# A change to a kernel

A Trainium2 kernel in Tile. Each change is traced through the code before it is run; then its result is given, and at the end why.

## The inputs

From the reference program:

~~~python
D_MODEL = 2048
BATCH = 1
SEQ = 512
DEPTH = 1
HEAD_DIM = 64
MIX_WIDTH = D_MODEL
SWA_WIDTH = 3 * MIX_WIDTH // 8
SWA_HEADS = SWA_WIDTH // HEAD_DIM
SWA_KV_HEADS = SWA_HEADS // 3
SWA_GROUP = SWA_HEADS // SWA_KV_HEADS
WINDOW = 128
SWA_BLOCK = 128
REL_BUCKETS = 32
REL_MAX_DIST = 128
GLA_WIDTH = 3 * MIX_WIDTH // 8
GLA_HEADS = 4
GLA_DV = GLA_WIDTH // GLA_HEADS
GLA_DK = GLA_DV // 2
GLA_LOWRANK = 16
GLA_CHUNK = 64
GATE_NORMALIZER = 16.0
GATE_LOG_MIN = -1.0
SB_WIDTH = MIX_WIDTH - SWA_WIDTH - GLA_WIDTH
SB_HEADS = SB_WIDTH // HEAD_DIM
SB_BLOCK = 128
D_FF = 4 * D_MODEL
RMS_EPS = 1e-6
NEG_INF = -1e30
PROJ_SIZES = (
    SWA_WIDTH, SWA_KV_HEADS * HEAD_DIM, SWA_KV_HEADS * HEAD_DIM,
    GLA_HEADS * GLA_DK, GLA_HEADS * GLA_DK, GLA_WIDTH, GLA_WIDTH, GLA_LOWRANK,
    SB_WIDTH, SB_WIDTH, SB_WIDTH,
)
PROJ_WIDTH = sum(PROJ_SIZES)
kernel_name = 'hybrid_swa_gla_stickbreak_block'
_drawn_inputs = setup_inputs
def setup_inputs(seed: int = 0) -> dict:
    key = jax.random.key(seed)
    ks = jax.random.split(key, 15)
    f32 = jnp.float32
    def nrm(k, shape, scale):
        return jax.random.normal(k, shape, f32) * scale
    def gain(k, shape):
        return 1.0 + 0.05 * jax.random.normal(k, shape, f32)
    return {
        'x': nrm(ks[0], (BATCH, SEQ, D_MODEL), 1.0),
        'norm_mix': gain(ks[1], (DEPTH, D_MODEL)),
        'w_in': nrm(ks[2], (DEPTH, D_MODEL, PROJ_WIDTH), D_MODEL ** -0.5),
        'swa_sinks': nrm(ks[3], (DEPTH, SWA_HEADS), 0.5),
        'rel_bias': nrm(ks[4], (REL_BUCKETS, SWA_HEADS), 0.5),
        'gla_gate_w': nrm(ks[5], (DEPTH, GLA_LOWRANK, GLA_HEADS * GLA_DK), GLA_LOWRANK ** -0.5),
        'gla_gate_b': nrm(ks[6], (DEPTH, GLA_HEADS * GLA_DK), 0.1),
        'gla_norm': gain(ks[7], (DEPTH, GLA_DV)),
        'swa_out_norm': gain(ks[8], (DEPTH, SWA_WIDTH)),
        'sb_out_norm': gain(ks[9], (DEPTH, SB_WIDTH)),
        'w_out': nrm(ks[10], (DEPTH, MIX_WIDTH, D_MODEL), MIX_WIDTH ** -0.5),
        'norm_mlp': gain(ks[11], (DEPTH, D_MODEL)),
        'w_mlp_in': nrm(ks[12], (DEPTH, D_MODEL, D_FF), D_MODEL ** -0.5),
        'w_mlp_out': nrm(ks[13], (DEPTH, D_FF, D_MODEL), D_FF ** -0.5),
        'norm_final': gain(ks[14], (D_MODEL,)),
    }
def setup_inputs(seed=0):
    import zlib
    import numpy as np
    out = dict(_drawn_inputs(seed))
    spreads = {}
    factors = {'swa_sinks': 5.782,
     'gla_gate_b': 4.081,
     'gla_norm': 10.212,
     'sb_out_norm': 7.697,
     'swa_out_norm': 4.263,
     'norm_mlp': 2.99}
    for name, (base, spread) in spreads.items():
        noise = np.random.default_rng([zlib.crc32(name.encode()), seed]).standard_normal(out[name].shape)
        drawn = base * np.exp(spread * noise) if base else spread * noise
        out[name] = __import__('jax').numpy.asarray(drawn.astype(out[name].dtype))
    for name, factor in factors.items():
        out[name] = (out[name] * factor).astype(out[name].dtype)
    return out
~~~

## The kernel

This version passes the check below.

~~~python
import math
from contextlib import ExitStack, nullcontext
import numpy as np
import concourse.bass as bass
import concourse.tile as tile
from concourse import mybir
from concourse._compat import with_exitstack
F32 = mybir.dt.float32
F32R = mybir.dt.float32r
BF16 = mybir.dt.bfloat16
I32 = mybir.dt.int32
AF = mybir.ActivationFunctionType
ALU = mybir.AluOpType
AX = mybir.AxisListType
P = 128
SEQ = 512
NT = SEQ // P
DM = 2048
DFF = 8192
HD = 64
SWA_H = 12
SWA_KV = 4
GLA_H = 4
DK = 96
DV = 192
LR = 16
SB_H = 8
EPS = 1e-6
NEG = -1e30
O_AQ, O_AK, O_AV = 0, 768, 1024
O_BQ, O_BK, O_BV, O_BR, O_LR = 1280, 1664, 2048, 2816, 3584
O_CQ, O_CK, O_CV = 3600, 4112, 4624
def host_constants():
    f = np.float32
    c = np.zeros((P, 4 * P + 2), f)
    i = np.arange(P)
    same = (i[:, None] // 64) == (i[None, :] // 64)
    c[:, 0:P] = np.eye(P, dtype=f)
    c[:, P : 2 * P] = ((i[:, None] <= i[None, :]) & same).astype(f)
    c[:, 2 * P : 3 * P] = ((i[:, None] > i[None, :]) & same).astype(f)
    c[:, 3 * P] = i < 64
    c[:, 3 * P + 1] = i >= 64
    c[:, 3 * P + 2 :] = np.where(i[None, :] >= i[:, None], f(NEG), f(0))
    dist = 255 - np.arange(384)
    inside = (dist >= 0) & (dist < 128)
    d = np.clip(dist, 0, 127)
    ratio = np.log(np.maximum(d, 1).astype(f) / f(16)) / f(math.log(128 / 16))
    large = np.minimum(16 + (ratio * f(16)).astype(np.int32), 31)
    bucket = np.where(d < 16, d, large)
    oh = np.zeros((33, 384), f)
    oh[bucket[inside], np.nonzero(inside)[0]] = 1
    oh[32] = np.where(inside, f(0), f(NEG))
    return c, oh
@with_exitstack
def trunk(ctx, tc, x, norm_mix, w_in, sinks, rel_bias, gate_w, gate_b, gla_norm,
          swa_norm, sb_norm, w_out, norm_mlp, w1, w2, norm_final, hconst, honehot, out):
    nc = tc.nc
    V, S, G, T = nc.vector, nc.scalar, nc.gpsimd, nc.tensor
    S.preload_act_table_set("natural_log_exp_and_others")
    cst = ctx.enter_context(tc.tile_pool(name="cst", bufs=1))
    wp = ctx.enter_context(tc.tile_pool(name="wp", bufs=2))
    tp4 = ctx.enter_context(tc.tile_pool(name="tp4", bufs=4))
    sm = ctx.enter_context(tc.tile_pool(name="sm", bufs=4))
    dp = ctx.enter_context(tc.tile_pool(name="dp", bufs=1, space=bass.MemoryType.DRAM))
    pg = ctx.enter_context(tc.tile_pool(name="pg", bufs=4, space=bass.MemoryType.PSUM))
    pz = ctx.enter_context(tc.tile_pool(name="pz", bufs=4, space=bass.MemoryType.PSUM))
    def bcast(src, n, parts=P):
        return src.rearrange("(o n) -> o n", o=1).broadcast_to([parts, n])
    ident = cst.tile([P, P], F32, name="ident")
    nc.sync.dma_start(ident, hconst[:, 0:P])
    mhalf = cst.tile([P, 4], F32, name="mhalf")
    V.memset(mhalf, -0.5)
    def rsqrt_mean(ss, n, width):
        v = sm.tile([P, n], F32, tag=f"v{n}", name="v")
        V.tensor_scalar(out=v, in0=ss, scalar1=1.0 / width, scalar2=EPS, op0=ALU.mult, op1=ALU.add)
        r = sm.tile([P, n], F32, tag=f"r{n}", name="r")
        G.tensor_tensor(out=r, in0=v, in1=mhalf[:, :n], op=ALU.pow)
        return r
    def split_psum(ps_ap, hi_ap, lo_ap):
        S.activation(hi_ap, ps_ap, AF.Copy)
        V.tensor_tensor(out=lo_ap, in0=ps_ap, in1=hi_ap.bitcast(F32), op=ALU.subtract)
    BANKS = {"z": 2, "o": 2}
    USE = {"tp": "o", "rps": "o", "bps": "o", "z": "z", "wtp": "o", "oC": "o", "lps": "o", "gate": "z", "bcum": "z",
           "blater": "z", "gtp": "o", "sp": "o", "dsp": "z", "oB": "o", "ptp": "o", "oA": "o"}
    def pbank(name):
        tag = USE[name]
        return pz.tile([P, 512], F32, tag=tag, name=name, bufs=BANKS[tag])
    def weights(segs, first=True):
        parts = []
        with tc.high_priority() if first else nullcontext():
            raw = wp.tile([P, 4, 512], F32, tag="raw", name="raw", bufs=2)
            c = 0
            for ap in segs:
                w = ap.shape[1]
                nc.sync.dma_start(raw[:, :, c : c + w], ap.rearrange("(k p) n -> p k n", p=P))
                c += w
            for half in range(2):
                part = raw[:, 2 * half : 2 * half + 2]
                hi = wp.tile([P, 2, 512], F32R, tag="whi", name="whi", bufs=3)
                lo = wp.tile([P, 2, 512], F32R, tag="wlo", name="wlo", bufs=3)
                S.activation(hi, part, AF.Copy)
                V.tensor_tensor(out=lo, in0=part, in1=hi.bitcast(F32), op=ALU.subtract)
                parts.append((hi, lo))
        return parts
    def products(ps, stat, mov, first, last):
        (sh, sl), (mh, ml) = stat, mov
        T.matmul(ps, lhsT=sh, rhs=mh, start=first, stop=False)
        T.matmul(ps, lhsT=sh, rhs=ml, start=False, stop=False)
        T.matmul(ps, lhsT=sl, rhs=mh, start=False, stop=last)
    def gemm_block(groups, acts, orient, evac, ahead=None):
        banks = []
        ng = len(groups)
        for gi, segs in enumerate(groups):
            wt = ahead(gi) if ahead else weights(segs)
            ah, al = acts[gi]
            for j in range(4):
                if gi == 0:
                    banks.append(pg.tile([P, 512], F32, tag="acc", name="acc"))
                js = slice(j * P, (j + 1) * P)
                for k in range(4):
                    wh, wl = wt[k // 2]
                    kk = k % 2
                    first = gi == 0 and k == 0
                    last = gi == ng - 1 and k == 3
                    if orient == "A":
                        products(banks[j], (ah[:, k, js], al[:, k, js]), (wh[:, kk], wl[:, kk]), first, last)
                    else:
                        products(banks[j], (wh[:, kk, js], wl[:, kk, js]), (ah[:, k], al[:, k]), first, last)
                if gi == ng - 1:
                    evac(j, banks[j])
    ph1 = ExitStack()
    hp = ph1.enter_context(tc.tile_pool(name="hp", bufs=4, side="right"))
    p0 = ph1.enter_context(tc.tile_pool(name="p0", bufs=1))
    ps = ph1.enter_context(tc.tile_pool(name="ps", bufs=1))
    p1 = ph1.enter_context(tc.tile_pool(name="p1", bufs=1))
    def new_h(name):
        return (hp.tile([P, 4, 512], F32R, tag="hh", name=name + "h"),
                hp.tile([P, 4, 512], F32R, tag="hl", name=name + "l"))
    def t4k(name, shape):
        return tp4.tile(list(shape), F32, tag="t", name=name)
    def sa(name, shape=(P, 512), dt=F32):
        return ps.tile(list(shape), dt, tag="sa", name=name, bufs=6)
    def sb(name, shape=(P, 384), dt=F32):
        return p0.tile(list(shape), dt, tag="sb", name=name, bufs=6)
    def own(tag, bufs, name, shape=(P, 512), dt=F32):
        pool = ps if tag in ("raw2", "qkh", "v", "bias") else p0 if tag == "bqk" else p1
        return pool.tile(list(shape), dt, tag=tag, name=name, bufs=bufs)
    def raw2(name):
        return own("raw2", 3, name)
    def qkh(name, shape=(P, 512), dt=F32):
        return own("qkh", 6, name, shape, dt)
    def stage(name):
        return own("stage", 3, name)
    def values(name):
        return own("v", 2, name, (P, NT, HD))
    def junk():
        return tp4.tile([P, 512], BF16, tag="junk", name="junk", bufs=2)
    def kgroups(cols):
        return [[w_in[g * 512 : (g + 1) * 512, a:b] for a, b in cols] for g in range(4)]
    gT = cst.tile([P, 16], F32, name="gT")
    nc.sync.dma_start(gT, norm_mix)
    hT = [new_h(f"hT{q}") for q in range(4)]
    ssq = sm.tile([P, NT, 4], F32, tag="ssq", name="ssq")
    cv_groups = kgroups([(O_CV, O_CV + 512)])
    cv_weights = {}
    for q in range(4):
        xs = []
        for t in range(NT):
            xt = [raw2] * 3 + [qkh] * 6 + [stage] * 3 + [sa] * 4
            xt = xt[4 * q + t]("xt")
            nc.sync.dma_start(xt, x[t * P : (t + 1) * P, q * 512 : (q + 1) * 512])
            xs.append(xt)
        if q < 2:
            cv_weights[q] = weights(cv_groups[q], False)
        for a in range(4):
            tp = pbank("tp")
            for t in range(NT):
                T.transpose(out=tp[:, t * P : (t + 1) * P], in_=xs[t][:, a * P : (a + 1) * P], identity=ident)
            g = gT[:, 4 * q + a : 4 * q + a + 1]
            S.activation(hT[q][0][:, a], tp, AF.Copy, scale=g)
            V.scalar_tensor_tensor(out=hT[q][1][:, a], in0=tp, scalar=g, in1=hT[q][0][:, a].bitcast(F32),
                                   op0=ALU.mult, op1=ALU.subtract)
        for t in range(NT):
            S.activation(junk(), xs[t], AF.Square, accum_out=ssq[:, t, q : q + 1])
    ss4 = sm.tile([P, NT], F32, tag="ss4", name="ss4")
    V.reduce_sum(ss4, ssq, axis=AX.X)
    rt = cst.tile([P, NT], F32, name="rt")
    V.tensor_copy(rt, rsqrt_mean(ss4, NT, DM))
    R = p1.tile([P, SEQ], F32, name="R")
    ones = p1.tile([P, P], F32, name="ones")
    V.memset(ones, 1.0)
    def spread_rows():
        rp_ = pbank("rps")
        for t in range(NT):
            diag = sb("diag", (P, P))
            V.tensor_scalar_mul(diag, ident, rt[:, t : t + 1])
            T.matmul(rp_[:, t * P : (t + 1) * P], lhsT=ones, rhs=diag, start=True, stop=True)
        V.tensor_copy(R, rp_)
    dmix = {k: dp.tile([SEQ, w], F32, name=f"dmix{k}") for k, w in ((1536, 512), (0, 512), (512, 256), (768, 256), (1024, 512))}
    ev = [0]
    def scale_out(dst, src, scale):
        ev[0] += 1
        if ev[0] % 2:
            S.activation(dst, src, AF.Copy, scale=scale)
        else:
            V.tensor_scalar_mul(dst, src, scale)
    def copy_out(dst, src):
        ev[0] += 1
        if ev[0] % 2:
            S.copy(dst, src)
        else:
            V.tensor_copy(dst, src)
    def ev_rows(dst):
        def f(j, ps):
            tl = stage("rows")
            scale_out(tl, ps, rt[:, j : j + 1])
            nc.sync.dma_start(dst(j), tl)
        return f
    def ev_cols(dst):
        def f(j, ps):
            tl = stage("cols")
            V.tensor_tensor(out=tl, in0=ps, in1=R, op=ALU.mult)
            nc.sync.dma_start(dst[j], tl)
        return f
    def pipeline(items, stages, between=None):
        state = [dict() for _ in items]
        for step in range(len(items) + len(stages) - 1):
            if between and step in between:
                between[step]()
            for si in range(len(stages) - 1, -1, -1):
                k = step - si
                if 0 <= k < len(items):
                    stages[si](state[k], *items[k])
    QS = HD ** -0.5
    dcv = dp.tile([SEQ, 512], F32, name="dcv")
    dcq, dck = ([dp.tile([P, SEQ], F32, name=f"{n}{j}") for j in range(4)] for n in ("dcq", "dck"))
    def cv_ahead(gi):
        return cv_weights[gi] if gi in cv_weights else weights(cv_groups[gi])
    gemm_block(cv_groups, hT, "A", ev_rows(lambda j: dcv[j * P : (j + 1) * P]), cv_ahead)
    spread_rows()
    con = p1.tile([P, 2 * P + 2], F32, name="con")
    nc.sync.dma_start(con, hconst[:, P : 3 * P + 2])
    tri = con[:, 0:P]
    later = con[:, P : 2 * P]
    ind = con[:, 2 * P : 2 * P + 2]
    negf = sb("negf", (P, P))
    nc.sync.dma_start(negf, hconst[:, 3 * P + 2 :])
    identb = p0.tile([P, P], BF16, name="identb")
    negb = p0.tile([P, P], BF16, name="negb")
    V.tensor_copy(identb, ident)
    V.tensor_copy(negb, negf)
    sinkb = ps.tile([P, SWA_H], F32, name="sinkb")
    nc.sync.dma_start(sinkb, bcast(sinks, SWA_H))
    ggla = p1.tile([P, DV], F32, name="ggla")
    nc.sync.dma_start(ggla, bcast(gla_norm, DV))
    gw2 = p1.tile([33, 384], F32, name="gw2")
    nc.sync.dma_start(gw2[0:16], gate_w)
    nc.sync.dma_start(gw2[16:32], gate_w)
    nc.sync.dma_start(gw2[32:33], gate_b.rearrange("(o n) -> o n", o=1))
    rb = p1.tile([33, SWA_H], F32, name="rb")
    nc.sync.dma_start(rb[0:32], rel_bias)
    V.memset(rb[32:33], 1.0)
    oh = sa("oh", (33, 384))
    nc.sync.dma_start(oh, honehot)
    bps = pbank("bps")
    T.matmul(bps[:SWA_H, :384], lhsT=rb, rhs=oh, start=True, stop=True)
    bv_sb = sa("bv_sb", (SWA_H, 384))
    V.tensor_copy(bv_sb, bps[:SWA_H, :384])
    bdram = dp.tile([SWA_H, P, 384], F32, name="bdram")
    nc.sync.dma_start(bdram, bv_sb.rearrange("h (o c) -> h o c", o=1).broadcast_to([SWA_H, P, 384]))
    gemm_block(kgroups([(O_CQ, O_CQ + 512)]), hT, "W", ev_cols(dcq))
    gemm_block(kgroups([(O_CK, O_CK + 512)]), hT, "W", ev_cols(dck))
    def twice(src):
        raw = raw2("raw2")
        for u in range(2):
            nc.sync.dma_start(raw[u * HD : (u + 1) * HD], src)
        return raw
    def split_q(raw):
        qh = qkh("qh", dt=F32R)
        S.activation(qh, raw, AF.Copy, scale=QS)
        hi = slice(HD, P)
        V.scalar_tensor_tensor(out=qh[hi], in0=raw[hi], scalar=QS, in1=qh[hi].bitcast(F32),
                               op0=ALU.mult, op1=ALU.subtract)
        return qh
    def split_k(raw):
        kh = qkh("kh", dt=F32R)
        kl = qkh("kl", (HD, 512), F32R)
        S.activation(kh, raw, AF.Copy)
        V.tensor_tensor(out=kl, in0=raw[:HD], in1=kh[:HD].bitcast(F32), op=ALU.subtract)
        return kh, kl
    def qk(z, qh, qs, k, ks, last=True):
        kh, kl = k
        T.matmul(z, lhsT=qh[:, qs], rhs=kh[:, ks], start=True, stop=False, skip_group_check=True)
        T.matmul(z, lhsT=qh[:HD, qs], rhs=kl[:, ks], start=False, stop=last, skip_group_check=True)
    hd, oC = {}, {}
    oc = [t4k("oc", (P, 2, 512)) for _ in range(2)]
    def sb_load(st, h, i):
        if i == 0:
            rows = slice(h % 2 * HD, h % 2 * HD + HD)
            v = values("cv")
            hd[h] = [twice(dcq[h // 2][rows]), twice(dck[h // 2][rows]), v]
            nc.sync.dma_start(v, dcv[:, h * HD : (h + 1) * HD].rearrange("(j p) d -> p j d", p=P))
    def sb_split(st, h, i):
        if i == 0:
            q, k, v = hd[h]
            hd[h] = split_q(q), split_k(k), v
    def sb_logits(st, h, i):
        n = (i + 1) * P
        m = max(n, 256)
        z = st["z"] = pbank("z")
        qh, k, _ = hd[h]
        qk(z[:, :m], qh, slice(i * P, n), k, slice(0, m), False)
        T.matmul(z[:, i * P : n], lhsT=identb, rhs=negb, start=False, stop=True, skip_group_check=True)
        e = st["e"] = sa("e")
        S.activation(e[:, :n], z[:, :n], AF.Abs)
        S.activation(e[:, :n], e[:, :n], AF.Exp, scale=-1.0)
        S.activation(e[:, :n], e[:, :n], AF.Ln, bias=1.0)
    def sb_weights(st, h, i):
        n = (i + 1) * P
        z, e = st["z"], st["e"]
        V.scalar_tensor_tensor(out=e[:, :n], in0=z[:, :n], scalar=0.0, in1=e[:, :n], op0=ALU.max, op1=ALU.add)
        c = st["c"] = sa("c")
        rev = slice(n - 1, None, -1)
        V.tensor_tensor_scan(out=c[:, rev], data0=e[:, rev], data1=e[:, rev],
                             initial=0.0, op0=ALU.add, op1=ALU.bypass)
        V.tensor_tensor(out=c[:, :n], in0=z[:, :n], in1=c[:, :n], op=ALU.subtract)
        S.activation(c[:, :n], c[:, :n], AF.Exp)
    def sb_transpose(st, h, i):
        n = (i + 1) * P
        tp = pbank("wtp")
        for j in range(i + 1):
            T.transpose(out=tp[:, j * P : (j + 1) * P], in_=st["c"][:, j * P : (j + 1) * P], identity=ident)
        wT = st["wT"] = sa("wT")
        copy_out(wT[:, :n], tp[:, :n])
    def sb_values(st, h, i):
        u = h % 2
        if i == 0 and u == 0:
            oC[h // 2] = pbank("oC")
        o = oC[h // 2]
        c = i * P + u * HD
        for j in range(i + 1):
            T.matmul(o[:, c : c + HD], lhsT=st["wT"][:, j * P : (j + 1) * P], rhs=hd[h][2][:, j],
                     start=(i == 0 and u == 0 and j == 0), stop=(i == NT - 1 and u == 1 and j == i),
                     skip_group_check=True)
        if u == 1 and i == NT - 1:
            for a in range(2):
                copy_out(oc[a][:, :, h // 2 * P : (h // 2 + 1) * P],
                         o[:, a * 256 : (a + 1) * 256].rearrange("p (i c) -> p i c", i=2))
    pipeline([(h, i) for h in range(SB_H) for i in range(NT)],
             [sb_load, sb_split, sb_logits, sb_weights, sb_transpose, sb_values])
    gsb = sa("gsb")
    nc.sync.dma_start(gsb, bcast(sb_norm, 512))
    ss = sm.tile([P, NT], F32, tag="ss4", name="ss4")
    for i in range(NT):
        S.activation(junk(), oc[i // 2][:, i % 2], AF.Square, accum_out=ss[:, i : i + 1])
    r = rsqrt_mean(ss, NT, 512)
    for i in range(NT):
        o = oc[i // 2][:, i % 2]
        V.scalar_tensor_tensor(out=o, in0=o, scalar=r[:, i : i + 1], in1=gsb, op0=ALU.mult, op1=ALU.mult)
        nc.sync.dma_start(dmix[1536][i * P : (i + 1) * P], o)
    dsil = [dp.tile([P, 768], F32, name=f"dsil{t}") for t in range(NT)]
    dav = dp.tile([SEQ, 256], F32, name="dav")
    def silu_rows(j, ps, c0):
        n = ps.shape[1]
        b, e = own("bqk", 3, "br", (P, 384))[:, :n], own("bv", 3, "sil", (P, 384))[:, :n]
        V.tensor_scalar_mul(b, ps, rt[:, j : j + 1])
        S.activation(e, b, AF.Abs)
        S.activation(e, e, AF.Exp, scale=-1.0)
        S.activation(e, e, AF.Ln, bias=1.0)
        V.scalar_tensor_tensor(out=e, in0=b, scalar=0.0, in1=e, op0=ALU.min, op1=ALU.subtract)
        S.activation(e, e, AF.Exp)
        V.tensor_tensor(out=e, in0=b, in1=e, op=ALU.mult)
        nc.sync.dma_start(dsil[j][:, c0 : c0 + n], e)
    def ev_avr(j, ps):
        a = own("avst", 1, "av", (P, 256))
        S.activation(a, ps[:, :256], AF.Copy, scale=rt[:, j : j + 1])
        nc.sync.dma_start(dav[j * P : (j + 1) * P], a)
        silu_rows(j, ps[:, 256:], 0)
    gemm_block(kgroups([(O_AV, O_AV + 256), (O_BR, O_BR + 256)]), hT, "A", ev_avr)
    def ev_br(j, ps):
        for u in range(2):
            silu_rows(j, ps[:, u * 256 : (u + 1) * 256], 256 + u * 256)
    gemm_block(kgroups([(O_BR + 256, O_BR + 768)]), hT, "A", ev_br)
    lraw = sa("lraw", (P, 16, LR))
    nc.sync.dma_start(lraw, w_in[:, O_LR : O_LR + LR].rearrange("(k p) n -> p k n", p=P))
    lsp = sa("lsp", (P, 16, 2 * LR), F32R)
    S.activation(lsp[:, :, 0:LR], lraw, AF.Copy)
    V.tensor_tensor(out=lsp[:, :, LR:], in0=lraw, in1=lsp[:, :, 0:LR].bitcast(F32), op=ALU.subtract)
    lps = pbank("lps")
    for k in range(16):
        ah, al = hT[k // 4]
        T.matmul(lps[: 2 * LR], lhsT=lsp[:, k], rhs=ah[:, k % 4], start=(k == 0), stop=False)
        T.matmul(lps[: 2 * LR], lhsT=lsp[:, k], rhs=al[:, k % 4], start=False, stop=(k == 15))
    blr = p0.tile([33, 512], F32, tag="blr", name="blr")
    V.memset(blr[32:33], 1.0)
    V.tensor_tensor(out=blr[0:32], in0=lps[0:32], in1=R[0:32], op=ALU.mult)
    dbc = [[dp.tile([P, 512], F32, name=f"dbc{i}{t}") for t in range(NT)] for i in range(3)]
    def b_block(i):
        gemm_block(kgroups([(O_BQ + i * 512, O_BQ + (i + 1) * 512)]), hT, "A", ev_rows(lambda j: dbc[i][j]))
    b_block(0)
    b_block(1)
    def b_rows(tag, name, t, c0):
        tl = own(tag, 3, name, (P, 384))
        a = 0
        while a < 384:
            i, c = divmod(c0 + a, 512)
            n = min(384 - a, 512 - c)
            nc.sync.dma_start(tl[:, a : a + n], dbc[i][t][:, c : c + n])
            a += n
        return tl
    trim = tri.bitcast(I32).rearrange("p (o q) -> p o q", o=1).broadcast_to([P, 4, P])
    gst = [None]
    def gl_load(st, t):
        st["bq"], st["bk"] = b_rows("bqk", "bq", t, 0), b_rows("bqk", "bk", t, 384)
    def gl_gates(st, t):
        ts = slice(t * P, (t + 1) * P)
        zp = pbank("gate")
        T.matmul(zp[:, :384], lhsT=blr[:, ts], rhs=gw2, start=True, stop=True)
        g = sb("g")
        S.activation(g, zp[:, :384], AF.Abs)
        S.activation(g, g, AF.Exp, scale=-1.0)
        S.activation(g, g, AF.Ln, bias=1.0)
        V.scalar_tensor_tensor(out=g, in0=zp[:, :384], scalar=0.0, in1=g, op0=ALU.min, op1=ALU.subtract)
        V.tensor_scalar(out=g, in0=g, scalar1=1.0 / 16.0, scalar2=-1.0, op0=ALU.mult, op1=ALU.max)
        bp = pbank("bcum")
        T.matmul(bp[:, :384], lhsT=tri, rhs=g, start=True, stop=True)
        qd, ki, ke = st["qd"], st["ki"], st["ke"] = sb("qd"), sb("ki"), sb("ke")
        S.activation(qd, bp[:, :384], AF.Exp)
        S.activation(ki, bp[:, :384], AF.Exp, scale=-1.0)
        V.scalar_tensor_tensor(out=qd, in0=st["bq"], scalar=DK ** -0.5, in1=qd, op0=ALU.mult, op1=ALU.mult)
        G.tensor_tensor(out=ki, in0=st["bk"], in1=ki, op=ALU.mult)
        lp = pbank("blater")
        T.matmul(lp[:, :384], lhsT=later, rhs=g, start=True, stop=True)
        for h in range(GLA_H):
            T.matmul(lp[:DK, 384 + 2 * h : 386 + 2 * h], lhsT=g[:, h * DK : (h + 1) * DK], rhs=ind, start=True, stop=True)
        S.activation(ke, lp[:, :384], AF.Exp)
        dec = st["dec"] = sm.tile([P, 8], F32, tag="dec", name="dec")
        S.activation(dec[:DK], lp[:DK, 384:392], AF.Exp)
        G.tensor_tensor(out=ke, in0=st["bk"], in1=ke, op=ALU.mult)
    def gl_scores(st, t):
        if t:
            load_v(st, t)
        for nm in ("qd", "ki"):
            tp = pbank("gtp")
            for h in range(GLA_H):
                T.transpose(out=tp[:DK, h * P : (h + 1) * P], in_=st[nm][:, h * DK : (h + 1) * DK], identity=ident)
            dT = st[nm + "T"] = t4k("dT", (P, 512))
            copy_out(dT[:DK], tp[:DK])
        sp = pbank("sp")
        for h in range(GLA_H):
            hs = slice(h * P, (h + 1) * P)
            T.matmul(sp[:, hs], lhsT=st["kiT"][:DK, hs], rhs=st["qdT"][:DK, hs], start=True, stop=True)
        sc = st["sc"] = sa("sc")
        G.memset(sc, 0.0)
        V.copy_predicated(sc.rearrange("p (h q) -> p h q", q=P), trim, sp.rearrange("p (h q) -> p h q", q=P))
    def load_v(st, t):
        st["bv"] = b_rows("bv", "bva", t, 768), b_rows("bv", "bvb", t, 1152)
    def gl_values(st, t):
        if t == 0:
            load_v(st, t)
        prev = []
        ke, dec, qdT, sc = (st[n] for n in ("ke", "dec", "qdT", "sc"))
        for c in range(2):
            state = gst[0]
            prev.append(state)
            if t == NT - 1 and c == 1:
                break
            cs = slice(c * 64, c * 64 + 64)
            new = tp4.tile([DK, 768], F32, tag="t1", name="st", bufs=2)
            for pr, vt in enumerate(st["bv"]):
                dsp = pbank("dsp")
                for u in range(2):
                    h = 2 * pr + u
                    us = slice(u * DV, (u + 1) * DV)
                    T.matmul(dsp[:DK, us], lhsT=ke[cs, h * DK : (h + 1) * DK], rhs=vt[cs, us], start=True, stop=True)
                for u in range(2):
                    h = 2 * pr + u
                    hv = slice(h * DV, (h + 1) * DV)
                    us = slice(u * DV, (u + 1) * DV)
                    if state is None:
                        V.tensor_copy(new[:, hv], dsp[:DK, us])
                    else:
                        V.scalar_tensor_tensor(out=new[:, hv], in0=state[:, hv], scalar=dec[:DK, 2 * h + c : 2 * h + c + 1],
                                               in1=dsp[:DK, us], op0=ALU.mult, op1=ALU.add)
            gst[0] = new
        ssb = sm.tile([P, GLA_H], F32, tag="ssb", name="ssb")
        ob = []
        for pr, vt in enumerate(st["bv"]):
            o = pbank("oB")
            for u in range(2):
                h = 2 * pr + u
                us = slice(u * DV, (u + 1) * DV)
                hv = slice(h * DV, (h + 1) * DV)
                T.matmul(o[:, us], lhsT=sc[:, h * P : (h + 1) * P], rhs=vt[:, us], start=(u == 0), stop=False,
                         skip_group_check=True)
                for c in range(2):
                    if prev[c] is not None:
                        cs = slice(c * 64, c * 64 + 64)
                        T.matmul(o[cs, us], lhsT=qdT[:DK, h * P + c * 64 : h * P + c * 64 + 64], rhs=prev[c][:, hv],
                                 start=False, stop=(u == 1 and c == 1), skip_group_check=True)
            for u in range(2):
                h = 2 * pr + u
                S.activation(junk()[:, :DV], o[:, u * DV : (u + 1) * DV], AF.Square, accum_out=ssb[:, h : h + 1])
            obp = own("ob", 3, "ob", (P, 384))
            V.tensor_copy(obp, o[:, :384])
            ob.append(obp)
        st["ob"], st["r"] = ob, rsqrt_mean(ssb, GLA_H, DV)
        st["sil"] = own("gsil", 1, "sil", (P, 768))
        nc.sync.dma_start(st["sil"], dsil[t])
    def gl_out(st, t):
        ts = slice(t * P, (t + 1) * P)
        for h in range(GLA_H):
            a = st["ob"][h // 2][:, h % 2 * DV : h % 2 * DV + DV]
            V.scalar_tensor_tensor(out=a, in0=a, scalar=st["r"][:, h : h + 1], in1=ggla, op0=ALU.mult, op1=ALU.mult)
        for pr in range(2):
            a = st["ob"][pr]
            G.tensor_tensor(out=a, in0=a, in1=st["sil"][:, pr * 384 : (pr + 1) * 384], op=ALU.mult)
        nc.sync.dma_start(dmix[768][ts], st["ob"][0][:, :256])
        nc.sync.dma_start(dmix[1024][ts, :128], st["ob"][0][:, 256:])
        nc.sync.dma_start(dmix[1024][ts, 128:], st["ob"][1])
    pipeline([(t,) for t in range(NT)], [gl_load, gl_gates, gl_scores, gl_values, gl_out],
             {3: lambda: b_block(2)})
    daqk = [[dp.tile([P, SEQ], F32, name=f"daqk{half}{j}") for j in range(4)] for half in range(2)]
    def aqk_block(half):
        gemm_block(kgroups([(O_AQ + 384 * half, O_AQ + 384 * half + 384), (O_AK + 128 * half, O_AK + 128 * half + 128)]),
                   hT, "W", ev_cols(daqk[half]))
    aqk_block(0)
    oa = [t4k("oa", (P, 768)) for _ in range(NT)]
    kv, qb, sw, oA = {}, {}, {}, {}
    def sw_load(st, h, ip):
        if ip:
            return
        g = h // 3
        blk = daqk[h // 6]
        if h % 3 == 0:
            v = values("av")
            kv[g] = [twice(blk[3][g % 2 * HD : (g % 2 + 1) * HD]), v]
            nc.sync.dma_start(v, dav[:, g * HD : (g + 1) * HD].rearrange("(j p) d -> p j d", p=P))
        bias = own("bias", 2, "bias", (P, 256))
        bsrc = bdram[h]
        nc.sync.dma_start(bias, bass.AP(bsrc.tensor, bsrc.offset + P - 1, [[383, P], [1, 256]]))
        qb[h] = [twice(blk[h % 6 // 2][h % 2 * HD : (h % 2 + 1) * HD]), bias]
    def sw_split(st, h, ip):
        if ip:
            return
        g = h // 3
        if h % 3 == 0:
            kv[g][0] = split_k(kv[g][0])
        qb[h][0] = split_q(qb[h][0])
    def sw_logits(st, h, ip):
        if h % 2 == 0 and ip == 0:
            sw[h // 2] = [sm.tile([P, NT, 2], F32, tag=n, name=n, bufs=3) for n in ("mx", "nm", "den")]
        mx, nm, den = sw[h // 2]
        qh, bias = qb[h]
        z = pbank("z")
        L = st["L"] = sa("L")
        for u in range(2):
            i = 2 * ip + u
            k0 = max(i - 1, 0) * P
            qk(z[:, u * 256 : (u + 1) * 256], qh, slice(i * P, (i + 1) * P), kv[h // 3][0], slice(k0, k0 + 256))
        for u in range(2):
            i = 2 * ip + u
            n = 256 if i else P
            us = slice(u * 256, u * 256 + n)
            V.tensor_tensor_reduce(out=L[:, us], in0=z[:, us], in1=bias[:, 256 - n :], scale=1.0,
                                   scalar=sinkb[:, h : h + 1], op0=ALU.add, op1=ALU.max,
                                   accum_out=mx[:, i, h % 2 : h % 2 + 1])
        ii = slice(2 * ip, 2 * ip + 2)
        V.tensor_scalar_mul(nm[:, ii, h % 2], mx[:, ii, h % 2], -1.0)
    def sw_probs(st, h, ip):
        mx, nm, den = sw[h // 2]
        hu = slice(h % 2, h % 2 + 1)
        for u in range(2):
            i = 2 * ip + u
            us = slice(u * 256, u * 256 + (256 if i else P))
            S.activation(st["L"][:, us], st["L"][:, us], AF.Exp, bias=nm[:, i, hu], accum_out=den[:, i, hu])
    def sw_transpose(st, h, ip):
        tp = pbank("ptp")
        pT = st["pT"] = sa("pT")
        for u in range(2):
            for j in range(2 if ip + u else 1):
                s = u * 256 + j * P
                T.transpose(out=tp[:, s : s + P], in_=st["L"][:, s : s + P], identity=ident)
        if ip:
            S.copy(pT, tp)
        else:
            S.copy(pT[:, :P], tp[:, :P])
            S.copy(pT[:, 256:], tp[:, 256:])
    def sw_values(st, h, ip):
        hu, hq = h % 2, h // 2
        if hu == 0 and ip == 0:
            oA[hq] = pbank("oA")
        o = oA[hq]
        v = kv[h // 3][1]
        for u in range(2):
            i = 2 * ip + u
            c = i * P + hu * HD
            for j in range(2 if i else 1):
                s = u * 256 + j * P
                T.matmul(o[:, c : c + HD], lhsT=st["pT"][:, s : s + P], rhs=v[:, max(i - 1, 0) + j],
                         start=(hu == 0 and i == 0 and j == 0), stop=(hu == 1 and i == NT - 1 and j == 1),
                         skip_group_check=True)
        if hu == 0 or ip == 0:
            return
        mx, nm, den = sw[hq]
        es = sm.tile([P, NT, 2], F32, tag="es", name="es")
        pair = sinkb[:, h - 1 : h + 1].rearrange("p (o a) -> p o a", o=1).broadcast_to([P, NT, 2])
        V.tensor_tensor(out=es, in0=pair, in1=mx, op=ALU.subtract)
        S.activation(es, es, AF.Exp)
        V.tensor_tensor(out=es, in0=es, in1=den, op=ALU.add)
        V.reciprocal(es, es)
        for i in range(NT):
            V.tensor_tensor(out=oa[i][:, hq * P : (hq + 1) * P].rearrange("p (a d) -> p a d", a=2),
                            in0=o[:, i * P : (i + 1) * P].rearrange("p (a d) -> p a d", a=2),
                            in1=es[:, i].rearrange("p (a o) -> p a o", o=1).broadcast_to([P, 2, HD]), op=ALU.mult)
    pipeline([(h, ip) for h in range(SWA_H) for ip in range(2)],
             [sw_load, sw_split, sw_logits, sw_probs, sw_transpose, sw_values],
             {12: lambda: aqk_block(1)})
    gswa = [sa("gswa", (P, 384)) for _ in range(2)]
    for c in range(2):
        nc.sync.dma_start(gswa[c], bcast(swa_norm[c * 384 : (c + 1) * 384], 384))
    ss = sm.tile([P, NT, 2], F32, tag="ss8", name="ss8")
    for i in range(NT):
        for c in range(2):
            S.activation(junk()[:, :384], oa[i][:, c * 384 : (c + 1) * 384], AF.Square, accum_out=ss[:, i, c : c + 1])
    ssr = sm.tile([P, NT], F32, tag="ss4", name="ss4")
    V.reduce_sum(ssr, ss, axis=AX.X)
    r = rsqrt_mean(ssr, NT, 768)
    for i in range(NT):
        for c in range(2):
            o = oa[i][:, c * 384 : (c + 1) * 384]
            V.scalar_tensor_tensor(out=o, in0=o, scalar=r[:, i : i + 1], in1=gswa[c], op0=ALU.mult, op1=ALU.mult)
        nc.sync.dma_start(dmix[0][i * P : (i + 1) * P], oa[i][:, :512])
        nc.sync.dma_start(dmix[512][i * P : (i + 1) * P], oa[i][:, 512:])
    ph1.close()
    s1 = ctx.enter_context(tc.tile_pool(name="s1", bufs=16, side="right", reuse_waits="tile"))
    s3 = ctx.enter_context(tc.tile_pool(name="s3", bufs=5, side="right", reuse_waits="tile"))
    s2 = ctx.enter_context(tc.tile_pool(name="s2", bufs=9, side="right", reuse_waits="tile"))
    rp = ctx.enter_context(tc.tile_pool(name="rp", bufs=2, reuse_waits="tile"))
    def slot(pool, name, shape, dt=F32):
        return pool.tile(list(shape), dt, tag="s", name=name)
    nbank = [-1]
    def bank(name):
        if nbank[0] < 0:
            if name != "Y":
                return pg.tile([P, 512], F32, tag="acc", name=name)
            nbank[0] = 4
        ring = [(pg, "acc", 4)] * 4 + [(pz, t, n) for t, n in BANKS.items() for _ in range(n)]
        pool, tag, bufs = ring[nbank[0] % 8]
        nbank[0] += 1
        return pool.tile([P, 512], F32, tag=tag, name=name, bufs=bufs)
    def add(out_, a, b, eng=G):
        eng.tensor_tensor(out=out_, in0=a, in1=b, op=ALU.add)
    def sub(out_, a, b, eng=G):
        eng.tensor_tensor(out=out_, in0=a, in1=b, op=ALU.subtract)
    ORDER = ("A11", "S1", "S2", "A12", "S3", "S4", "A22")
    ORDER0 = ("A11", "A12", "S1", "S2", "S4", "S3", "A22")
    def t_operands(quad, order):
        b11, b12, b21, b22 = ([quad(i, j, h) for h in range(2)] for i in (1, 2) for j in (1, 2))
        shape = [P, b11[0].shape[1], b11[0].shape[2]]
        def diff(o, a, b):
            for h in range(2):
                sub(o[h], a[h], b[h])
        t1 = []
        src = {"A11": b11, "S1": t1, "S2": b11, "A12": b21, "S3": b12, "S4": b22, "A22": b21}
        for p in order:
            with tc.high_priority():
                res = []
                for half in src[p]:
                    hi = wp.tile(shape, F32R, tag="whi", name="whi", bufs=3)
                    lo = wp.tile(shape, F32R, tag="wlo", name="wlo", bufs=3)
                    S.activation(hi, half, AF.Copy)
                    V.tensor_tensor(out=lo, in0=half, in1=hi.bitcast(F32), op=ALU.subtract)
                    res.append((hi, lo))
                if p == order[order.index("S1") - 1]:
                    t1.extend(tp4.tile(shape, F32, tag="t1", name="t1", bufs=2) for _ in range(2))
                    diff(t1, b12, b11)
                    diff(b12, b22, b12)
                    diff(b11, b22, t1)
                if p == max("S1", "A12", key=order.index):
                    diff(b21, b21, b11)
            yield p, res
    def raw_tiles(srcs):
        res = []
        with tc.high_priority():
            for i, ap in enumerate(srcs):
                raw = (wp, rp)[i // 2].tile([P, 4, 512], F32, tag="raw", name="raw", bufs=2)
                nc.sync.dma_start(raw, ap.rearrange("(k p) n -> p k n", p=P))
                res.append(raw)
        return res
    def strassen(quad, sops, mm, nb, after, order=ORDER, before=None, by_rows=False):
        X = Y = Z = None
        for p, wt in t_operands(quad, order):
            if before:
                before(p)
            if p == "A11":
                X = dst = [bank("X") for _ in range(nb)]
            elif p == "S1":
                Z = dst = [bank("Z") for _ in range(nb)]
            elif p == "A12":
                Y = dst = [bank("Y") for _ in range(nb)]
            else:
                dst = Z if p == "S4" else X
            starts = p in ("A11", "S1", "A12")
            for us in ((0,), (1,)) if by_rows and p == order[-1] else ((0, 1),):
                for h in range(2):
                    mm(dst, sops[p], wt[h], h, h == 0 and starts, us)
                after(p, X, Y, Z, us)
    def row_group(acc, sops, wsrc, k1, k2, done=None, order=ORDER):
        for np_ in range(2):
            raws = raw_tiles([wsrc[k : k + 512, n * 1024 + np_ * 512 : n * 1024 + np_ * 512 + 512]
                              for k in (k1, k2) for n in range(2)])
            def quad(i, j, h):
                return raws[2 * (i - 1) + j - 1][:, 2 * h : 2 * h + 2]
            def mm(dst, s, wt, h, start, rows):
                (sh, sl, _), (wh, wl) = s, wt
                for u in rows:
                    us = slice(u * P, (u + 1) * P)
                    for k in range(2):
                        kc = 2 * h + k
                        T.matmul(dst[u], lhsT=sh[:, kc, us], rhs=wh[:, k], start=start and k == 0, stop=False, skip_group_check=True)
                        T.matmul(dst[u], lhsT=sh[:, kc, us], rhs=wl[:, k], start=False, stop=False, skip_group_check=True)
                        T.matmul(dst[u], lhsT=sl[:, kc, us], rhs=wh[:, k], start=False, stop=h == 1 and k == 1, skip_group_check=True)
            def after(p, X, Y, Z, rows):
                todo = {"A11": (X, 0, 0), "S1": (Z, 1, 1), "S2": (X, 0, 1), "A12": (Y, 0, 0),
                        "S3": (X, 1, 1), "S4": (Z, 0, 1), "A22": (X, 1, 0)}[p]
                bk, th, nh = todo
                for u in rows:
                    a = acc[2 * th + u][nh][:, np_ * 512 : np_ * 512 + 512]
                    V.tensor_tensor(out=a, in0=bk[u], in1=a, op=ALU.add)
                if done:
                    done(p, np_, rows)
            strassen(quad, sops, mm, 2, after, order, by_rows=done and np_)
    places = [(s1, s1, True)] * 7 + [(s1, s2, True)] + [(s2, s2, True)] * 3
    def new_op():
        pool = places.pop(0)
        return slot(pool[0], "sh", (P, 4, 256), F32R), slot(pool[1], "sl", (P, 4, 256), F32R), pool
    def will_free(*names_ops):
        places.extend(op[2] for op in names_ops)
    def split_bank(ps, hi, lo):
        S.activation(hi, ps, AF.Copy)
        V.tensor_tensor(out=lo, in0=ps, in1=hi.bitcast(F32), op=ALU.subtract)
    def nat_transpose(nat, op, u):
        ps = bank("tp")
        for k in range(4):
            T.transpose(out=ps[:, k * P : (k + 1) * P], in_=nat[:, k * P : (k + 1) * P], identity=ident)
        us = slice(u * P, (u + 1) * P)
        split_bank(ps.rearrange("p (k q) -> p k q", q=P), op[0][:, :, us], op[1][:, :, us])
    def load_acc(src):
        rows = []
        acc_pool = {(2, 0): s2, (3, 0): s2, (1, 1): s1}
        for t in range(NT):
            rows.append([slot(acc_pool.get((t, nh), s3), "acc", (P, 1024)) for nh in range(2)])
            for nh in range(2):
                nc.sync.dma_start(rows[t][nh], src(t, nh))
        return rows
    def s_operands(a, put, spare, eng, order=ORDER):
        def each(f, o, x, y):
            for u, tiles in enumerate(zip(o, x, y)):
                f(*tiles, eng[u % len(eng)])
        t = []
        for p in order:
            if p == "S1":
                each(sub, a[1, 1], a[1, 1], a[2, 1])
                each(add, a[2, 1], a[2, 1], a[2, 2])
            elif p == "S2":
                t.extend(spare())
                each(sub, t, a[2, 2], a[1, 1])
            elif p == "S4":
                each(sub, a[1, 2], a[1, 2], t)
            put(p, {"A11": a[1, 1], "S1": a[2, 1], "S2": t, "A12": a[1, 2], "S3": a[1, 1],
                    "S4": a[1, 2], "A22": a[2, 2]}[p])
            yield p
    QUADS = ((1, 1), (2, 1), (2, 2), (1, 2))
    def mixed_operands(k1, k2, tile_=lambda n: tp4.tile([P, 2, 512], F32, tag="t", name=n)):
        a, sops = {}, {}
        for i, j in QUADS:
            n = tile_("nat")
            k0, c0 = (k1, k2)[j - 1], 0
            while c0 < 512:
                src = dmix[k0 + c0]
                w = src.shape[1]
                nc.sync.dma_start(n[:, :, c0 : c0 + w], src[(i - 1) * 256 : i * 256].rearrange("(u p) c -> p u c", p=P))
                c0 += w
            a[i, j] = [n]
        def put(name, tiles):
            op = sops[name] = new_op()
            for u in range(2):
                nat_transpose(tiles[0][:, u], op, u)
        list(s_operands(a, put, lambda: [tile_("nat")], (G if k1 else V,)))
        will_free(*(sops[p] for p in ORDER))
        return sops
    with tc.high_priority():
        sops = mixed_operands(1536, 1024, lambda n: slot(s3, n, (P, 2, 512)))
    acc = load_acc(lambda t, nh: x[t * P : (t + 1) * P, nh * 1024 : (nh + 1) * 1024])
    row_group(acc, sops, w_out, 1536, 1024)
    sops = mixed_operands(0, 512)
    dx2 = [[dp.tile([P, 1024], F32, name=f"dx2{t}{nh}") for nh in range(2)] for t in range(NT)]
    gml = []
    for nh in range(2):
        g = tp4.tile([P, 1024], F32, tag="t", name="gml")
        nc.sync.dma_start(g, bcast(norm_mlp[nh * 1024 : (nh + 1) * 1024], 1024))
        gml.append(g)
    up_ops = {}
    xsq = [sm.tile([P, 4], F32, tag="ssq4", name="xsq") for _ in range(NT)]
    quad = {(th + 1, nh + 1): [acc[2 * th + u][nh] for u in range(2)] for th in range(2) for nh in range(2)}
    places.extend([(s2, s2, False), (s3, s1, False), (s3, s3, False)])
    def put2(name, tiles):
        ops = up_ops[name] = [new_op(), new_op()]
        for u in range(2):
            for h in range(2):
                nat_transpose(tiles[u][:, h * 512 : (h + 1) * 512], ops[h], u)
    hn = [tp4.tile([P, 1024], F32, tag="t", name="hn") for _ in range(2)]
    def row_scale(sq, t):
        ss = sm.tile([P, 1], F32, tag="ss", name="ss")
        V.reduce_sum(ss, sq[t], axis=AX.X)
        return rsqrt_mean(ss, 1, DM)
    def norm_rows(t):
        r = row_scale(xsq, t)
        for nh in range(2):
            q = quad[t // 2 + 1, nh + 1][t % 2]
            if t % 2 == 0:
                S.activation(q, q, AF.Copy, scale=r)
            else:
                V.tensor_scalar_mul(q, q, r)
    FINAL = {"A12": (0, 0), "S3": (1, 1), "S4": (0, 1), "A22": (1, 0)}
    def squares(sq, t, nh, np_):
        junk = tp4.tile([P, 512], BF16, tag="junk", name="junk", bufs=2)
        S.activation(junk, acc[t][nh][:, np_ * 512 : np_ * 512 + 512], AF.Square,
                     accum_out=sq[t][:, 2 * np_ + nh : 2 * np_ + nh + 1])
    def x2_done(p, np_, rows):
        if p not in FINAL:
            return
        th, nh = FINAL[p]
        cs = slice(np_ * 512, np_ * 512 + 512)
        for u in rows:
            t = 2 * th + u
            squares(xsq, t, nh, np_)
            nc.sync.dma_start(dx2[t][nh][:, cs], acc[t][nh][:, cs])
            dst = hn[u] if p == "A22" else acc[t][nh]
            eng = V if np_ else G
            eng.tensor_tensor(out=dst[:, cs], in0=acc[t][nh][:, cs], in1=gml[nh][:, cs], op=ALU.mult)
        if np_ and p == "S4":
            norm_rows(0)
            norm_rows(1)
    quad[2, 1] = hn
    row_group(acc, sops, w_out, 0, 512, x2_done, ORDER0)
    up_gen = s_operands(quad, put2, lambda: [acc[2 + u][0] for u in range(2)], (V, G), ORDER0)
    def up_operand(p):
        assert next(up_gen) == p
        if p == "A12":
            norm_rows(2)
            norm_rows(3)
    NG = DFF // 1024
    da = [dp.tile([1024, SEQ], F32, name=f"da{g}") for g in range(NG)]
    for b in range(DFF // 512):
        raws = raw_tiles([w1[k * 512 : (k + 1) * 512, b * 512 : (b + 1) * 512] for k in range(4)])
        def wquad(i, j, h):
            return raws[2 * (i - 1) + h][:, :, (j - 1) * 256 : j * 256]
        def mm(dst, s, wt, h, start, rows):
            (sh, sl, _), (wh, wl) = s[h], wt
            for j in range(2):
                js = slice(j * P, (j + 1) * P)
                o = dst[0][:, j * 256 : (j + 1) * 256]
                for k in range(4):
                    T.matmul(o, lhsT=wh[:, k, js], rhs=sh[:, k], start=start and j == 0 and k == 0, stop=False, skip_group_check=True)
                    T.matmul(o, lhsT=wh[:, k, js], rhs=sl[:, k], start=False, stop=False, skip_group_check=True)
                    T.matmul(o, lhsT=wl[:, k, js], rhs=sh[:, k], start=False, stop=h == 1 and k == 3, skip_group_check=True)
        ot = [tp4.tile([P, 2, 512], F32, tag="t", name="ot") for _ in range(2)]
        def view(th, nh):
            return ot[nh][:, :, th * 256 : (th + 1) * 256]
        def finish(th, nh):
            v = view(th, nh)
            G.tensor_tensor(out=v, in0=v, in1=v, op=ALU.mult)
        def after(p, X, Y, Z, rows):
            bk = {"S1": Z, "S4": Z, "A12": Y}.get(p, X)[0].rearrange("p (j q) -> p j q", j=2)
            th, nh, first = {"A11": (0, 0, 1), "S1": (1, 1, 1), "S2": (0, 1, 1), "A12": (0, 0, 0),
                             "S3": (1, 1, 0), "S4": (0, 1, 0), "A22": (1, 0, 1)}[p]
            v = view(th, nh)
            if p == "A22":
                S.activation(v, bk, AF.Relu)
            elif first:
                S.copy(v, bk)
            else:
                V.tensor_tensor(out=v, in0=bk, in1=v, op=ALU.add)
                S.activation(v, v, AF.Relu)
            if not first or p == "A22":
                finish(th, nh)
        strassen(wquad, up_ops, mm, 1, after, *((ORDER0, up_operand) if b == 0 else ()))
        for nh in range(2):
            r0 = b % 2 * 512 + nh * 256
            nc.sync.dma_start(da[b // 2][r0 : r0 + 256].rearrange("(j p) q -> p j q", p=P), ot[nh])
    fsq = [sm.tile([P, 4], F32, tag="ssq4", name="fsq") for _ in range(NT)]
    gfin = []
    def finish_rows(t):
        r = row_scale(fsq, t)
        for nh in range(2):
            a = acc[t][nh]
            if nh == 0:
                S.activation(a, a, AF.Copy, scale=r)
            else:
                V.tensor_scalar_mul(a, a, r)
            nc.sync.dma_start(out[t * P : (t + 1) * P, nh * 1024 : (nh + 1) * 1024], a)
    def y_done(p, np_, rows):
        if p not in FINAL:
            return
        th, nh = FINAL[p]
        cs = slice(np_ * 512, np_ * 512 + 512)
        for u in rows:
            t = 2 * th + u
            squares(fsq, t, nh, np_)
            eng = V if np_ and p == "A22" else G
            a = acc[t][nh][:, cs]
            eng.tensor_tensor(out=a, in0=a, in1=gfin[nh][:, cs], op=ALU.mult)
            if np_ and p == "A22":
                finish_rows(t)
        if np_ and p == "S3":
            finish_rows(0)
            finish_rows(1)
    will_free(*(op for p in ORDER for op in up_ops[p]))
    places = [pool for pool in places if pool[2]]
    def down_operands(g):
        a, sops = {}, {}
        for i, j in QUADS:
            if g == 0 and j == 2:
                v = slot(s2, "av", (P, 4, 256))
            else:
                v = tp4.tile([P, 4, 256], F32, tag="t", name="av")
            k0 = (j - 1) * 512
            nc.sync.dma_start(v, da[g][k0 : k0 + 512, (i - 1) * 256 : i * 256].rearrange("(k p) q -> p k q", p=P))
            a[i, j] = [v]
        def put(name, tiles):
            op = sops[name] = new_op()
            S.activation(op[0], tiles[0], AF.Copy)
            V.tensor_tensor(out=op[1], in0=tiles[0], in1=op[0].bitcast(F32), op=ALU.subtract)
        list(s_operands(a, put, lambda: [tp4.tile([P, 4, 256], F32, tag="t", name="av")], (G,)))
        will_free(*(sops[p] for p in ORDER))
        return sops
    for g in range(NG):
        sops = down_operands(g)
        if g == 0:
            acc = load_acc(lambda t, nh: dx2[t][nh])
        if g == NG - 1:
            pool = places.pop(0)
            for nh in range(2):
                gt = slot(pool[nh], "gfin", (P, 1024))
                nc.sync.dma_start(gt, bcast(norm_final[nh * 1024 : (nh + 1) * 1024], 1024))
                gfin.append(gt)
        row_group(acc, sops, w2, g * 1024, g * 1024 + 512, *((y_done, ORDER0) if g == NG - 1 else ()))
_INS = ['x', 'norm_mix', 'w_in', 'swa_sinks', 'rel_bias', 'gla_gate_w', 'gla_gate_b', 'gla_norm',
        'swa_out_norm', 'sb_out_norm', 'w_out', 'norm_mlp', 'w_mlp_in', 'w_mlp_out', 'norm_final']
def kernel(**inputs):
    import concourse.bacc as _bacc
    from concourse.bass_utils import run_bass_kernel_spmd as _run
    nc = _bacc.Bacc("TRN2", target_bir_lowering=False, num_devices=1)
    arrays, args = {}, []
    def add(name, a):
        arrays[name] = a
        args.append(nc.dram_tensor(name, a.shape, mybir.dt.from_np(a.dtype), kind="ExternalInput").ap())
    for name in _INS:
        a = np.ascontiguousarray(inputs[name])
        if name not in ("rel_bias", "norm_final"):
            a = a[0]
        if name == "norm_mix":
            a = a.reshape(16, P).T
        add(f"in_{name}", np.ascontiguousarray(a))
    c, oh = host_constants()
    add("const_masks", c)
    add("const_buckets", oh)
    args.append(nc.dram_tensor("out", (SEQ, DM), F32, kind="ExternalOutput").ap())
    with tile.TileContext(nc, schedule_with_timeline_sim=True) as tc:
        trunk(tc, *args)
    r = _run(nc, [arrays], core_ids=[0])
    return np.asarray(r.results[0]["out"]).reshape(1, SEQ, DM)
~~~

## The check

Each version is built for the chip and then run in the instruction-level simulator with its race detector on. The run must end, and the outputs must be finite and agree with the reference within bounds. A version can fail by a data race, a semaphore race, a deadlock, NaN or inf, wrong values, a read of memory that it has not written, or a refusal by the build. The simulator fills memory that was never written with NaN and refuses most reads of bytes that still belong to an earlier tile. Tile gives a tile its slot at its first write; tiles of one tag take their slots in the order in which the code first writes them, while other ready work may be reordered; a deadlock over slots is found when the kernel is built. The race detector takes semaphore waits and drains, with what follows from them, as order. Queue order serves between TensorE's matmuls and transposes, except in the row-tile case below; on another engine it does not order a compute instruction's write after an earlier compute instruction's read, whatever the distance. It also counts as data races, when nothing orders them, two engines on one PSUM bank and 32-partition quadrant, reads included; two matmuls from different row tiles of one tiling mode into one bank and quadrant; and two Pool instructions in which different Q7 cores both read or both write the same 16 partitions, the cores being counted from each operand's start partition. A wait on an engine's compute instruction covers its earlier compute instructions. Most reads of SBUF or PSUM bytes last written under another tensor's name are refused, padding included.

## Change 1, to the kernel above

~~~diff
--- before.py
+++ after.py
@@ -82,6 +82,7 @@
     BANKS = {"z": 2, "o": 2}
     USE = {"tp": "o", "rps": "o", "bps": "o", "z": "z", "wtp": "o", "oC": "o", "lps": "o", "gate": "z", "bcum": "z",
            "blater": "z", "gtp": "o", "sp": "o", "dsp": "z", "oB": "o", "ptp": "o", "oA": "o"}
+    SLOTS = {"e": "se", "c": "sc", "wT": "sw", "L": "se", "pT": "sw"}
     def pbank(name):
         tag = USE[name]
         return pz.tile([P, 512], F32, tag=tag, name=name, bufs=BANKS[tag])
@@ -139,7 +140,8 @@
     def t4k(name, shape):
         return tp4.tile(list(shape), F32, tag="t", name=name)
     def sa(name, shape=(P, 512), dt=F32):
-        return ps.tile(list(shape), dt, tag="sa", name=name, bufs=6)
+        tag = SLOTS.get(name, "sc")
+        return ps.tile(list(shape), dt, tag=tag, name=name, bufs=2)
     def sb(name, shape=(P, 384), dt=F32):
         return p0.tile(list(shape), dt, tag="sb", name=name, bufs=6)
     def own(tag, bufs, name, shape=(P, 512), dt=F32):
~~~

### Trace

1. Hunk 1 adds the dict `SLOTS`, which maps "e" and "L" to `se`, "c" to `sc`, and "wT" and "pT" to `sw`. Hunk 2 changes `sa`: the single tag `sa` with `bufs=6` becomes the tag `SLOTS.get(name, "sc")` with `bufs=2`. Pool `ps` is the only one touched; no shape, PSUM bank or semaphore line changes.

2. Space in `ps`. Before: 6 × 2048 B = 12288 B. After: the largest `se` tile is `e`/`L` at (P, 512) fp32, 2048 B; the largest `sw` tile is `wT`/`pT` at 2048 B; the largest `sc` tile is 2048 B (`c`, `xt`, `gsb`, `sc`, and `lsp` with 16·32·4). Three tags × 2 × 2048 = 12288 B. The total is unchanged, so there is no space refusal.

3. Name resolution. `SLOTS` is assigned in `trunk` before `sa` is defined, and `sa` first runs in the `q` loop. Operands keep their shape, dtype and memory, so legality is unaffected.

4. Which names fall to the default `sc`? `xt`, `oh`, `bv_sb`, `c`, `gsb`, `lraw`, `lsp`, `sc`, `gswa`. These share two slots. The question for each is how many must be live at once.

5. `xt` first. `xt = [raw2] * 3 + [qkh] * 6 + [stage] * 3 + [sa] * 4` has 16 entries, indexed by `4 * q + t`. Entries 0–2 are `raw2`, 3–8 `qkh`, 9–11 `stage`, 12–15 `sa`. For q = 0 (0–3), q = 1 (4–7) and q = 2 (8–11) no `sa` tile is taken. For q = 3, t = 0..3, all four are `sa("xt")`, hence four tiles in tag `sc` with two slots.

6. First writes by slot: `nc.sync.dma_start(xt, x[...])` for t = 0 takes slot 0 and for t = 1 slot 1. The DMA for t = 2 needs one of the two slots back, so it waits for every accessor of xs[0] or of xs[1]. Those are the transposes `in_=xs[t][:, a * P : (a + 1) * P]` for a = 0, 1, 2, 3 and the later `S.activation(junk(), xs[t], AF.Square, ...)`.

7. Can all accessors of xs[0] finish without xs[2]? The a = 0 transpose of xs[0] writes `pbank("tp")`, tag `o`, `BANKS["o"]` = 2. The a = 1 transpose writes the second bank. The a = 2 tile needs the a = 0 or the a = 1 bank released. Either bank's readers are `S.activation(hT[q][0][:, a], tp, ...)` and the `scalar_tensor_tensor`, which read the whole of `tp`, and so need the transposes from xs[2] and xs[3] into it.

8. The cycle, then: the DMA of xs[2] waits for the release of xs[0] or xs[1]; that needs the a = 2 and a = 3 transposes of that tile; the a = 2 one needs the a = 0 or the a = 1 bank; that bank's evacuation needs the transpose of xs[2]; that needs the DMA of xs[2]. Reordering ready work does not help, since none of these is ready. The banks left over from q = 2 only delay the start; they add no third `o` slot.

9. Could the other tags lend a slot? `se` and `sw` are separate tags, empty at this point, and an `xt` tile cannot use them. In the unchanged code six slots held all four `xt`, so the cycle did not exist there.

10. Remaining places, briefly. `oh` and `bv_sb`: two tiles, two slots. `lraw` and `lsp`: two. `gswa`: two, each loaded once. `e` is written in `sb_logits` and last read in `sb_weights` one step later, so two are live. `c` spans `sb_weights` to `sb_transpose`, and `wT` spans `sb_transpose` to `sb_values`, also two. `L` spans `sw_logits`, `sw_probs` and `sw_transpose`: three steps. Within a step the later stage is written first, so the transpose of item k−2 precedes the logits of item k, and two slots serve.

11. Weighing. Races and values stay Tile's to order, and no new access is unsynchronised. The one fault is the slot cycle at q = 3. It holds on every schedule, because the four tiles are needed together by each of four transposed banks and only two banks exist. The forecast is a deadlock over slots found when the kernel is built.

Verdict before the run: it deadlocks (chance of passing: 3 in 100).

### Result

The version deadlocked.

~~~text
DeadlockException: Deadlock detected!
Tile xt_259 (needed by I-260, InstDMACopy from kernel.py::173) is waiting for a slot of tag 'sc' of pool 'ps' (bufs=2); all of that tag's slots are held by xt_255, xt_257.
Tile tp_277 (needed by I-278, InstMatmult from kernel.py::180) is waiting for a slot of tag 'o' of pool 'pz' (bufs=2); all of that tag's slots are held by tp_263, tp_270.
Tile whi_599 (needed by I-601, InstActivation from kernel.py::102) is waiting for a slot of tag 'whi' (without tag= or offset=, a tile's tag is its name) of pool 'wp' (bufs=3); all of that tag's slots are held by whi_484, whi_488, whi_595.
Tile acc_603 (needed by I-604, InstMatmult from kernel.py::108) is waiting for a slot of tag 'acc' (without tag= or offset=, a tile's tag is its name) of pool 'pg' (bufs=4); all of that tag's slots are held by acc_324, acc_337, acc_350, acc_363.
Tile raw_713 (needed by I-714, InstDMACopy from kernel.py::96) is waiting for a slot of tag 'raw' (without tag= or offset=, a tile's tag is its name) of pool 'wp' (bufs=2); all of that tag's slots are held by raw_593, raw_655.
If the tiles on a line above must be live at the same time, raise bufs= for their tag or give some of them another tag.
  line 973, in kernel: with tile.TileContext(nc, schedule_with_timeline_sim=True) as tc:
~~~

## Trying a fix

Steps 5 to 8 found this: xt_259 waits on tag `sc` (bufs=2), held by xt_255 and xt_257, while tp_277 waits on `o`, held by tp_263 and tp_270. This repair is to hold four q = 3 tiles; two fit the empty `se`, at no extra space.

~~~diff
--- before.py
+++ after.py
@@ -83,5 +83,5 @@
     USE = {"tp": "o", "rps": "o", "bps": "o", "z": "z", "wtp": "o", "oC": "o", "lps": "o", "gate": "z", "bcum": "z",
            "blater": "z", "gtp": "o", "sp": "o", "dsp": "z", "oB": "o", "ptp": "o", "oA": "o"}
-    SLOTS = {"e": "se", "c": "sc", "wT": "sw", "L": "se", "pT": "sw"}
+    SLOTS = {"xe": "se", "e": "se", "c": "sc", "wT": "sw", "L": "se", "pT": "sw"}
     def pbank(name):
         tag = USE[name]
@@ -170,5 +170,5 @@
         for t in range(NT):
             xt = [raw2] * 3 + [qkh] * 6 + [stage] * 3 + [sa] * 4
-            xt = xt[4 * q + t]("xt")
+            xt = xt[4 * q + t]("xe" if t < 2 else "xt")
             nc.sync.dma_start(xt, x[t * P : (t + 1) * P, q * 512 : (q + 1) * 512])
             xs.append(xt)
~~~

At q = 3 the tiles for t = 0 and 1 take `se` and those for t = 2 and 3 take `sc`, so all four loads can finish before any transpose releases a bank. The pool stays at 12288 B for these tags. The tightest later uses are two `L`, the pair `lraw` and `lsp`, and two `gswa`; each fits two slots in program order. A hidden second cycle is the remaining, small risk. Chance of passing: 94 in 100.

The patched version passed the check.

The run confirms that two `xe` tiles in `se` and two `xt` tiles in `sc` break the cycle, and that the later users of `sc`, `se` and `sw` fit two slots each; the patched version was not run on a chip. The patch cures the fault and keeps the whole split. It gives up only the separation of input tiles from `se`, whose first `e` must follow the release of an `xe` tile.

## Why change 1 failed

The deciding rule, from the message and the language of tags, is that tiles live together must not exceed the slots of their tag. Tile gives the slots in the order of first writes, and a free slot of another tag is of no use to a waiting tile. In the passing kernel one tag `sa` with `bufs=6` held the four tiles of q = 3, so every `tp` bank could fill and be read.

On a chip. The build stops while the instructions are being ordered, so no program exists and nothing reaches a chip.

The trace in hindsight. The forecast was right. Steps 5 to 8 decided it.

Step 4 is false in listing `c` among the names that "fall to the default": `SLOTS` maps it to `sc` explicitly. Step 10 is false in "so two are live" for `e` and "also two" for `c` and `wT`: stages run last first, so the reader of item k−1 is written before the writer of item k, and only one needs to be live.

Step 10 left out `gsb`, `pT` and the scores tile `sc`. The patched version, which keeps the three two-slot tags, settles that those later uses fit.

To carry over. When one tag with many slots is split into several smaller ones, list every name that lands on each new tag, the default one included, and compare the tiles that must be live together with that tag's `bufs`, along with the PSUM slots their consumers hold.
